# A change to a kernel

A Trainium2 kernel in raw Bass. Each change is traced through the code before it is run; then its result is given, and at the end why.

## The inputs

From the reference program:

~~~python
D_MODEL = 1024
BATCH = 1
SEQ = 256
DEPTH = 2
N_MEM = 256
HEAD_DIM = 64
ROT_DIM = HEAD_DIM // 4
ROPE_THETA = 500000.0
EPS = 1e-6
NEG_INF = -1e30
N_MIXERS = 3
A_HEADS = D_MODEL // HEAD_DIM
A_WIDTH = A_HEADS * HEAD_DIM
A_PATTERNS = ((128, 1), (512, 4), (2048, 16))
A_BLOCK = 64
B_HEADS = D_MODEL // (2 * HEAD_DIM)
B_WIDTH = B_HEADS * 2 * HEAD_DIM
B_QBLOCK = 128
C_HEADS = D_MODEL // HEAD_DIM
C_KV_HEADS = max(1, C_HEADS // 8)
C_GROUP = C_HEADS // C_KV_HEADS
C_Q_WIDTH = C_HEADS * HEAD_DIM
C_KV_WIDTH = C_KV_HEADS * HEAD_DIM
C_RADIUS = 128
C_BLOCK = 128
X_HEADS = 4
X_HEAD_DIM = D_MODEL // X_HEADS
_FF_RAW = -(-8 * D_MODEL // 3)
D_FF = -(-_FF_RAW // 256) * 256
N_A = len(range(0, DEPTH, N_MIXERS))
N_B = len(range(1, DEPTH, N_MIXERS))
N_C = len(range(2, DEPTH, N_MIXERS))
N_META = 16
DN_HEADS = 4
DN_DK = 128
DN_DV = 128
DN_KEY = DN_HEADS * DN_DK
DN_VAL = DN_HEADS * DN_DV
CONV_W = 4
CHUNK = 64
SA_HEADS = 8
SA_DH = 64
SA_W = SA_HEADS * SA_DH
def setup_inputs(seed=0):
    out = dict(first_inputs(seed))
    for name, value in second_inputs(seed + 1).items():
        if name != "x":
            out[name + "_2"] = value
    return out
def setup_inputs(seed=0):
    import zlib
    import numpy as np
    out = dict(_drawn_inputs(seed))
    spreads = {}
    factors = {'b_lam_q1': 5.668, 'dn_norm_g_2': 6.242, 'b_grp_2': 8.0, 'b_rtr_2': 4.083}
    for name, (base, spread) in spreads.items():
        noise = np.random.default_rng([zlib.crc32(name.encode()), seed]).standard_normal(out[name].shape)
        drawn = base * np.exp(spread * noise) if base else spread * noise
        out[name] = __import__('jax').numpy.asarray(drawn.astype(out[name].dtype))
    for name, factor in factors.items():
        out[name] = (out[name] * factor).astype(out[name].dtype)
    return out
~~~

## The kernel

This version passes the check below. Parts that the changes do not touch are left out, as marked.

~~~python
import math
from contextlib import ExitStack
import numpy as np
import concourse.bass as bass
from concourse import mybir
F32 = mybir.dt.float32
I32 = mybir.dt.int32
F32R = mybir.dt.float32r
U32 = mybir.dt.uint32
BF16 = mybir.dt.bfloat16
ALU = mybir.AluOpType
ACT = mybir.ActivationFunctionType
AX = mybir.AxisListType
P = 128
DM = 1024
KT = DM // P
S1 = 256
META = 16
# ... lines 19 to 21 left out
FT = DFF // P
HD = 64
# ... lines 24 to 26 left out
RAW, HIGH = 6, 4
# ... lines 28 to 54 left out
def tables():
    i = np.arange(128)
    one = {k: np.zeros((128, w), np.float32) for k, w in TABLES.items()}
    two = {k: np.zeros((128, w), np.float32) for k, w in TABLES2.items()}
# ... lines 59 to 100 left out
def build(nc, A, out):
    ctx = ExitStack()
    with ctx:
        def sb(name, shape, dt=F32, stack=ctx):
            return stack.enter_context(nc.sbuf_tensor(name, shape, dt))
        def sem(name):
            return ctx.enter_context(nc.semaphore(name))
# ... lines 108 to 110 left out
        def two_views(name, shape, stack=ctx):
# ... lines 112 to 122 left out
        uT, oT, sq, hT = (held(n) for n in range(4))
        tab1 = sb("tables1", [P, W1])
        ones = sb("ones", [P, P])
        eps6 = sb("eps6", [P, 1])
        gains = sb("gains", [P, 113 + 2 * 81])
        std = sb("std", [P, S2])
        rstd = sb("rstd", [P, S2])
        yT = sb("yT", [P, KT, S2])
        first = ExitStack()
        memn = sb("memn", [P, KT, S1], stack=first)
        probs = two_views("probs", [P, 3, 2, 2 * S1], stack=first)
        probsT = two_views("probsT", [P, 2, 2 * S1], stack=first)
# ... lines 135 to 140 stand in the diff
        qkv = two_views("qkv", [P, 3, KT * S1], stack=first)
        first.close()
        bays = ring[:, :, :].rearrange("p s n -> p (s n)").rearrange("p (b n) -> p b n", b=RAW + HIGH + 2)
        raw, high = bays[:, 0:RAW], bays[:, RAW:RAW + HIGH]
        uH, oH = (bays[:, RAW + HIGH + a].rearrange("p (k t) -> p k t", k=KT) for a in range(2))
        def r12(x):
            return bass.AP(tensor=twins[x.tensor.name], offset=x.offset, ap=x.ap)
        ident = tab1[:, O1["ident"][0]:O1["ident"][0] + P]
# ... lines 149 to 152 left out
        hx = hT[:, :, META:S2]
        qT = qkv[:, 0, :].rearrange("p (k t) -> p k t", k=KT)
        kT = qkv[:, 1, :].rearrange("p (k t) -> p k t", k=KT)
        vt = qkv[:, 2, :].rearrange("p (t n) -> p t n", t=2)
# ... lines 157 to 161 left out
        hid = qkv[:, :, :].rearrange("p a n -> p (a n)")[:, 0:FT * S1].rearrange("p (f t) -> p f t", f=FT)
        flat = lambda x: x[:, :, :].rearrange("p k t -> p (k t)")[:, 0:2 * DM].rearrange("p (t n) -> p t n", t=2)
        xin, memin, uT_flat = flat(yT), flat(oT), flat(uT)
        rmax = small[:, 0:12].rearrange("p (a c j) -> p a c j", a=3, c=2)
        nmax = small[:, 12:24].rearrange("p (a c j) -> p a c j", a=3, c=2)
        den = small[:, 24:36].rearrange("p (a c j) -> p a c j", a=3, c=2)
# ... lines 168 to 173 stand in the diff
        tab2 = sb("tables2", [P, W2], stack=second)
        small_w = sb("small_w", [P, KT, 144], stack=second)
        router_w = sb("router_w", [P, KT, 36], stack=second)
# ... lines 177 to 293 left out
        full = [sem(f"psum_full{b}") for b in range(BANKS)]
        free = [sem(f"psum_free{b}") for b in range(BANKS)]
# ... lines 296 to 305 left out
        x_in = sem("x_in")
        mem_in = sem("mem_in")
        x_ready = sem("x_ready")
# ... lines 309 to 315 stand in the diff
        q_raw = sem("q_raw")
        qk_ready = sem("qk_ready")
        xqk_raw = sem("xqk_raw")
        v_ready = sem("v_ready")
# ... lines 320 to 329 left out
        silu_ready = sem("silu_ready")
# ... lines 331 to 407 left out
        tiles = {}
        turn = [0]
        def take(*key, bank=None):
            if bank is None:
                bank = turn[0] % BANKS
                turn[0] += 1
            use[bank] += 1
            tiles[key] = (bank, use[bank])
# ... lines 416 to 422 left out
        def bay_chunk(key, src, last, k=KT):
            bay_of[key] = len(bay_order)
            bay_order.append((k, src, last))
        def chunk(key, parts, last, slot=None):
# ... lines 427 to 472 left out
        take("norm", 0)
        for l in range(DEPTH):
            kind = "AB"[l]
# ... lines 476 to 484 stand in the diff
                bay_chunk(("qk", l, g), cols(w_in, 256 * g, 256 * g + 256), ("qk", l, g))
            for c in range(4):
# ... lines 487 to 489 left out
            for g in range(4):
                take("mk", l, g)
                bay_chunk(("mk", l, g), cols(wkv, 256 * g, 256 * g + 256), ("mk", l, g))
                if kind == "B" and g == 0:
                    for c in range(4):
# ... lines 495 to 502 stand in the diff
                take("mv", l, c)
                bay_chunk(("mv", l, c), cols(wkv, 1024 + 256 * c, 1280 + 256 * c), ("mv", l, c))
            for g in range(4):
                take("xq", l, g)
                bay_chunk(("xq", l, g), cols(A["x_wq"][l], 256 * g, 256 * g + 256), ("xq", l, g))
# ... lines 508 to 525 stand in the diff
                        last = ("part", l, g, a)
                        parts_used[0] += 1
# ... lines 528 to 534 stand in the diff
        chunk_order.append(("second", None, None))
        PROJ = [("dq", 0), ("dk", 4), ("dv", 8), ("dz", 12)]
        INDEX, ROT = [("iq", 4), ("ik", 1)], [("sq", 4), ("sk", 4)]
# ... lines 538 to 558 left out
        def rot_tiles(which):
            names = [(nm, i) for nm, cnt in which for i in range(cnt)]
            base = 0 if which is INDEX else 5
# ... lines 562 to 746 left out
        def _(pe):
            def begin(*key):
                b, u = tiles[key]
                if u > 1:
                    pe.wait_ge(free[b], u - 1)
                return b
# ... lines 753 to 790 left out
            def sum_squares(n, sem_, base, groups, width):
                b = begin("norm", n)
                for k in range(KT):
                    if k % (KT // groups) == 0:
                        pe.wait_ge(sem_, base + k // (KT // groups) + 1)
# ... lines 796 to 801 stand in the diff
                    if what == "S":
                        for c in range(score_tiles(kind)):
                            b = begin("S", l, kind, m, c)
                            for j in range(2):
# ... lines 806 to 810 left out
                                else:
                                    ft, p0 = (m // 2, HD * (m % 2)) if kind == "A" else (m, HD * c)
# ... lines 813 to 825 left out
                    else:
                        pe.wait_ge(pt_ready, base_s + m + 1)
                        pT = probsT[:, m % 2, :]
                        if kind == "A":
                            p0 = HD * (m % 2)
# ... lines 831 to 846 left out
            for name, src, arrived in (("xT", xin, x_in), ("memT", memin, mem_in)):
                pe.wait_ge(arrived, 16)
# ... lines 849 to 862 left out
            def u_of(k):
                return r12(uH[:, k, :]), r12(uT[:, k, 0:S1])
            def o_src(k):
                return r12(oH[:, k, :]), r12(oT[:, k, 0:S1])
            for l in range(DEPTH):
# ... lines 868 to 891 stand in the diff
                pe.wait_ge(v_ready, 8 * l + 4)
                attention(l, kind)
                pe.wait_ge(mem_u, 4 * l + 4)
                for g in range(4):
                    project(("mk", l, g), u_of)
                    if kind == "B" and g == 0:
                        pe.wait_ge(sub_sq, 1)
                        for c in range(4):
                            b = begin("sub", c)
                            nc.tensor.matmul(ps[:, b, :].rearrange("p (a t) -> p a t", a=2), ones[:, :],
                                             sq[:, 2 * c:2 * c + 2, 0:S1], start=True, stop=True).then_inc(full[b], 1)
                if kind == "B":
                    pe.wait_ge(sub_done, 4)
                else:
# ... lines 906 to 917 stand in the diff
                pe.wait_ge(v_ready, 8 * l + 8)
                attention(l, "X")
# ... lines 920 to 931 stand in the diff
                        w = split_weights("d", l, g, a)
                        for nt in range(2):
                            for k in range(8 * a, min(8 * a + 8, FT)):
                                if g == 0 and nt == 0 and k % 2 == 0:
                                    pe.wait_ge(hid_ready, 11 * l + k // 2 + 1)
                                at = (k - 8 * a) * 256 + nt * P
                                last = split_products(ps[:, b, nt * S1:(nt + 1) * S1], [x[:, at:at + P] for x in w],
# ... lines 939 to 945 stand in the diff
            for k in range(KT):
                last = nc.tensor.transpose(ps[:, b, 16 * k:16 * k + 16], meta_rows[:, k * P:(k + 1) * P], ident[0:16, 0:16])
# ... lines 948 to 959 left out
            def sum_features(key, src, arrived, base, each=4):
                b = begin(*key)
                for k in range(KT):
                    if k % each == 0:
                        pe.wait_ge(arrived, base + k // each + 1)
                    last = nc.tensor.matmul(ps[:, b, 0:S2], ones[:, :], src[:, k, :], start=(k == 0), stop=(k == KT - 1))
# ... lines 966 to 972 stand in the diff
                pe.wait_ge(small_in, 48 * (l + 1))
                b = begin("sm", l)
# ... lines 975 to 998 left out
                for n, (t0, L, W) in enumerate(QUERY):
                    for h in range(SH):
                        p0 = HD * (h % 2)
# ... lines 1002 to 1008 left out
                for i in range(8):
                    pe.wait_ge(l2_sq, 8 * l + i + 1)
                    b = begin("l2", l, i)
                    nc.tensor.matmul(ps[:, b, 0:S2], ones[:, :], sq[:, i, :], start=True, stop=True).then_inc(full[b], 1)
# ... lines 1013 to 1016 left out
                def scores_of(g):
# ... lines 1018 to 1020 left out
                    for j in range(H):
                        p0 = HD * odd
# ... lines 1023 to 1084 left out
                    each_head(("vt", l, n), lambda b, h: nc.tensor.transpose(
                        ps[0:L, b, h * P:(h + 1) * P], cv_v[:, h, t0:t0 + L], ident))
# ... lines 1087 to 1281 left out
        def _(act):
            def filled(*key):
                b, u = tiles[key]
                act.wait_ge(full[b], u)
                return b
            split = [0]
            def high_until(last):
                while split[0] < len(bay_order):
                    n = split[0]
                    if last is not None and n >= HIGH and n - HIGH > max(i for i, c in enumerate(bay_order) if c[2] == last):
                        return
                    if last is None and n >= HIGH:
                        return
                    if n >= HIGH:
                        b, u = tiles[bay_order[n - HIGH][2]]
                        act.wait_ge(full[b], u)
                    act.wait_ge(bay_loaded[n % RAW], 16 * (n // RAW + 1))
# ... lines 1299 to 1331 stand in the diff
            def attention(l, kind):
                base = {"A": 0, "B": 20, "X": 16 if l == 0 else 28}[kind]
                scale = 1.0 / 16 if kind == "X" else 0.125
                n = items(kind)
                def exps(m):
                    act.wait_ge(max_ready, base + m + 1)
# ... lines 1338 to 1351 left out
                for m in range(n):
                    b = filled("T", l, kind, m)
                    nc.scalar.activation(probsT[:, m % 2, :], ps[:, b, :], ACT.Copy).then_inc(pt_ready, 1)
# ... lines 1355 to 1358 left out
            for c in range(4):
                b = filled("xT", c)
                nc.scalar.activation(hx[:, 2 * c:2 * c + 2, :], ps[:, b, :].rearrange("p (a t) -> p a t", a=2),
                                     ACT.Copy).then_inc(x_ready, 1)
# ... lines 1363 to 1369 left out
            nc.scalar.activation(gains[:, :], ps[:, b, 0:275], ACT.Copy).then_inc(gain_cols, 1)
            nc.scalar.drain().then_inc(free[b], 1)
            squares_of(memn, S1, pre_sq)
            norm_root(0)
# ... lines 1374 to 1383 stand in the diff
                    nc.scalar.activation(rope[:, :, :], rope[:, :, :], ACT.Sin).then_inc(rope_ready, 1)
                    act.wait_ge(lam_args, 1)
                    nc.scalar.activation(lam_parts[:, 2:4], lam_parts[:, 0:2], ACT.Exp).then_inc(lam_exp, 1)
                for g in range(8):
                    b = filled("qk", l, g)
                    dst = (qT if g < 4 else kT)[:, 2 * (g % 4):2 * (g % 4) + 2, :].rearrange("p a t -> p (a t)")
                    nc.scalar.activation(dst, ps[:, b, :], ACT.Copy).then_inc(q_raw, 1)
# ... lines 1391 to 1395 left out
                if kind == "B":
                    act.wait_ge(o_ready, O_DONE[(l, kind)])
                    for a in range(2):
                        ins = nc.scalar.activation(sq[:, 4 * a:4 * a + 4, 0:S1], oT[:, 4 * a:4 * a + 4, 0:S1], ACT.Square)
                    ins.then_inc(sub_sq, 1)
                for g in range(4):
                    b = filled("mk", l, g)
                    dst = kT[:, 2 * g:2 * g + 2, :].rearrange("p a t -> p (a t)")
                    nc.scalar.activation(dst, ps[:, b, :], ACT.Copy).then_inc(xqk_raw, 1)
                    nc.scalar.drain().then_inc(free[b], 1)
                    if kind == "B" and g == 0:
                        for c in range(4):
                            b = filled("sub", c)
                            nc.scalar.activation(yT[:, 2 * c:2 * c + 2, 0:S1], ps[:, b, :].rearrange("p (a t) -> p a t", a=2),
# ... lines 1410 to 1445 stand in the diff
            act.wait_ge(zeros2, 1)
            def copy_out(key, dst, src, sem_, **kw):
                b = filled(*key)
                nc.scalar.activation(dst, src(b), ACT.Copy, **kw).then_inc(sem_, 1)
# ... lines 1450 to 1452 left out
            for l in range(DEPTH):
# ... lines 1454 to 1456 left out
                nc.scalar.activation(tok[0:16, 2, :], ps[0:16, b, 32:48], ACT.Copy).then_inc(tok_ready, 1)
# ... lines 1458 to 1465 left out
                for n, (t0, L, W) in enumerate(QUERY):
                    for h in range(SH):
# ... lines 1468 to 1471 left out
                        nc.scalar.activation(relu_s[0:L, h % 2, 0:W], ps[0:L, b, 0:W], ACT.Relu, scale=0.125).then_inc(relu_ready, 1)
# ... lines 1473 to 1475 left out
                for i in range(4):
                    b = filled("c", l, 12 + i)
                    nc.scalar.activation(z_gate[:, i, :], ps[:, b, 0:S2], ACT.Silu).then_inc(free[b], 1)
                for i in range(12):
                    act.wait_ge(conv_acc, 12 * l + i + 1)
                    x = cv_qk[:, i, :] if i < 8 else cv_v[:, i - 8, :]
                    nc.scalar.activation(x, x, ACT.Silu).then_inc(conv_out, 1)
                    if i < 8:
                        nc.scalar.drain()
                        nc.scalar.activation(sq[:, i, :], x, ACT.Square).then_inc(l2_sq, 1)
                for i in range(8):
                    b = filled("l2", l, i)
                    nc.scalar.activation(yT[:, i, :], ps[:, b, 0:S2], ACT.Sqrt, bias=(eps128 if i < 4 else eps6)[:, :],
                                         scale=128.0 if i < 4 else 1.0).then_inc(l2_root, 1)
                    nc.scalar.drain().then_inc(free[b], 1)
                for what, nm, i, j in [t for t in rot_tiles(ROT) if t[0] == "proj"]:
                    copy_out(("proj", l, nm, i), dict(sq=qs, sk=ks)[nm][:, i, :], lambda b: ps[:, b, 0:S2], raw2,
                             scale=0.125 if nm == "sq" else 1.0)
                for n, (t0, L) in enumerate(TOK):
                    copy_out(("sv", l, n), vs[0:L, n, :], lambda b: ps[0:L, b, :], vs_ready)
                def exp_scores(g):
                    n, odd, c0, H = GROUPS[g]
                    W = QUERY[n][2]
                    b = filled("aS", l, g)
                    act.wait_ge(max2, 8 * l + g + 1)
                    for j in range(H if n < 2 else 1):
                        ins = nc.scalar.activation(probs2[:, g % 3, j * W:j * W + W], ps[:, b, j * W:j * W + W], ACT.Exp,
# ... lines 1503 to 1599 left out
            for t in range(2):
                for c in range(2):
                    b = filled("outT", t, c)
                    nc.scalar.activation(uT_flat[:, t, 512 * c:512 * c + 512], ps[:, b, :], ACT.Copy).then_inc(out_sb, 1)
        @block.gpsimd
        def _(pool):
            for n, (k, _, _) in enumerate(bay_order):
                pool.wait_ge(high_ready, n + 1)
                w = raw[:, n % RAW, 0:k * 256]
                nc.gpsimd.tensor_tensor(r12(w), w, r12(high[:, n % HIGH, 0:k * 256]).bitcast(F32), ALU.subtract).then_inc(rest_ready, 1)
# ... lines 1610 to 1643 left out
        def _(dve):
            def settle():
                nc.vector.drain()
            def filled(*key):
                b, u = tiles[key]
                dve.wait_ge(full[b], u)
                return b
            def over(x, n):
                return x.unsqueeze(1).broadcast_to([P, n, x.shape[-1]])
            def split_in_place(x, xh):
                settle()
                nc.vector.tensor_copy(r12(xh), x)
                settle()
                return nc.vector.tensor_tensor(r12(x), x, r12(xh).bitcast(F32), ALU.subtract)
            def split_out(x, xh, src):
                settle()
# ... lines 1660 to 1687 stand in the diff
                for k in (2 * c, 2 * c + 1):
                    nc.vector.tensor_scalar(uT[:, k, 0:S1], memn[:, k, :], gains[:, 48 + 8 * l + k:49 + 8 * l + k],
                                            None, ALU.mult)
                split_in_place(uT[:, 2 * c:2 * c + 2, 0:S1], uH[:, 2 * c:2 * c + 2, :]).then_inc(mem_u, 1)
            def attention(l, kind):
                base = {"A": 0, "B": 20, "X": 16 if l == 0 else 28}[kind]
                scale = 1.0 / 16 if kind == "X" else 0.125
                n = items(kind)
                def maxima(m):
                    settle()
                    for t in range(score_tiles(kind)):
# ... lines 1699 to 1701 left out
                        if kind == "A":
                            nc.vector.tensor_tensor(probs[:, s, c, :], src, maskA, ALU.add).then_inc(free[b], 1)
# ... lines 1704 to 1708 left out
                    nc.vector.tensor_scalar(nmax[:, s, c0:c + 1, :], rmax[:, s, c0:c + 1, :],
                                            -scale, None, ALU.mult).then_inc(max_ready, 1)
                def normalise(m):
# ... lines 1712 to 1714 left out
                    dve.wait_ge(exp_ready, base + m + 1)
# ... lines 1716 to 1720 left out
                    for j in range(2):
                        p = probs[:, s, c, j * S1:(j + 1) * S1]
                        ins = nc.vector.tensor_scalar(p, p, rden[:, s, c, j:j + 1], None, ALU.mult)
                    if kind == "B":
                        settle()
                        for j in range(2):
                            p = probs[:, s, 0, j * S1:(j + 1) * S1]
                            p1 = probs[:, s, 1, j * S1:(j + 1) * S1]
                            ins = nc.vector.scalar_tensor_tensor(out=p, in0=p1, scalar=rden[:, s, 1, j:j + 1], in1=p,
                                                                 op0=ALU.mult, op1=ALU.add)
                    ins.then_inc(p_ready, 1)
                def heads_out(m):
                    if kind == "A":
# ... lines 1734 to 1737 left out
                        split_out(oT[:, m // 2, 0:S1], oH[:, m // 2, :], ps[:, b, 0:S1]).then_inc(o_ready, 1)
                    elif kind == "B":
                        b = filled("V", l, kind, m)
                        nc.vector.tensor_copy(oT[:, m, 0:S1], ps[:, b, 0:S1]).then_inc(o_ready, 1)
# ... lines 1742 to 1758 left out
            nc.vector.memset(ones[:, :], 1.0).then_inc(memset_done, 1)
            nc.vector.memset(eps6[:, :], 1e-6).then_inc(memset_done, 1)
# ... lines 1761 to 1780 left out
            nc.vector.tensor_scalar(rope[:, 0, :], angle, math.pi, -math.pi, ALU.min, ALU.max).then_inc(rope_args, 1)
# ... lines 1782 to 1784 left out
            for a in range(2):
                ins = nc.vector.reduce_sum(lam_parts[:, a:a + 1], lamv[:, 2 * a, :], AX.X)
            ins.then_inc(lam_args, 1)
            dve.wait_ge(gain_cols, 1)
            dve.wait_ge(std_ready, 1)
            nc.vector.reciprocal(rstd[:, 0:S1], std[:, 0:S1]).then_inc(memn_ready, 1)
            settle()
            nc.vector.tensor_tensor(memn[:, :, :], memn[:, :, :], over(rstd[:, 0:S1], KT), ALU.mult)
            nc.vector.tensor_scalar(gains[:, 112:113], gains[:, 112:113], 1.0 - LAM_INIT, None, ALU.mult)
            dve.wait_ge(x_ready, 4)
# ... lines 1795 to 1817 stand in the diff
                        two = slice(2 * c, 2 * c + 2)
                        dve.wait_ge(sub_std, c + 1)
                        nc.vector.reciprocal(yT[:, two, 0:S1], yT[:, two, 0:S1])
                        settle()
# ... lines 1822 to 1841 stand in the diff
                return x.unsqueeze(2).broadcast_to([L, DH, w])
            def all_heads(x, L, w):
                return x.unsqueeze(1).broadcast_to([L, DH, w])
            b, u = tiles[("d", 1, 3)]
# ... lines 1846 to 1859 left out
            for l in range(DEPTH):
# ... lines 1861 to 1872 left out
                def rotate(which):
                    for what, nm, i, j in [t for t in rot_tiles(which) if t[0] == "rot2"]:
# ... lines 1875 to 1880 left out
                        nc.vector.tensor_tensor(x, x, rot2_tmp[:, :], ALU.add).then_inc(rot_done, 1)
# ... lines 1882 to 1890 left out
                nc.vector.tensor_tensor(g_tok[:, :, :], gate_x[:, :, :], over(neg_a[:, :], 3), ALU.mult).then_inc(gb_ready, 1)
# ... lines 1892 to 1938 left out
                def largest(g):
                    n, odd, c0, H = GROUPS[g]
                    W = QUERY[n][2]
# ... lines 1942 to 2238 left out
~~~

## The check

Each version is built for the chip and then run in the instruction-level simulator with its race detector on. The run must end, and the outputs must be finite and agree with the reference within bounds. A version can fail by a data race, a semaphore race, a deadlock, NaN or inf, wrong values, a read of memory that it has not written, or a refusal by the build. The simulator fills memory that was never written with NaN and refuses most reads of bytes that still belong to an earlier tile. The race detector takes semaphore waits and drains, with what follows from them, as order. Queue order serves between TensorE's matmuls and transposes, except in the row-tile case below; on another engine it does not order a compute instruction's write after an earlier compute instruction's read, whatever the distance. It also counts as data races, when nothing orders them, two engines on one PSUM bank and 32-partition quadrant, reads included; two matmuls from different row tiles of one tiling mode into one bank and quadrant; and two Pool instructions in which different Q7 cores both read or both write the same 16 partitions, the cores being counted from each operand's start partition. A wait on an engine's compute instruction covers its earlier compute instructions. Most reads of SBUF or PSUM bytes last written under another tensor's name are refused, padding included.

## Change 1, to the kernel above

~~~diff
--- before.py
+++ after.py
@@ -135,6 +135,9 @@
         rope = sb("rope", [P, 2, S1], stack=first)
         rot_tmp = sb("rot_tmp", [P, 2 * S1], stack=first)
         small = sb("small", [P, 64], stack=first)
+        rstd_u = sb("rstd_u", [P, S1], stack=first)
+        eps_u = sb("eps_u", [P, S1], stack=first)
+        rope_u = sb("rope_u", [P, 2, S1], stack=first)
         lamv = sb("lamv", [P, 4, HD], stack=first)
         pos_i = sb("pos_i", [P, S1], I32, stack=first)
         grows = sb("gain_rows", [P, 3, P], stack=first)
@@ -168,6 +171,7 @@
         rden = small[:, 36:48].rearrange("p (a c j) -> p a c j", a=3, c=2)
         lam = small[:, 48:49]
         lam_parts = small[:, 50:54]
+        rstd_tok = small[:, 54:56]
         h_rows = nc.dram_tensor("h_rows", (S2, DM), F32).ap()
         ps = ctx.enter_context(nc.psum_tensor("ps", [P, BANKS, BANK_W], F32))
         second = ExitStack()
@@ -309,7 +313,11 @@
         pre_sq = sem("pre_sq")
         post_sq = sem("post_sq")
         std_ready = sem("std_ready")
+        uh_ready = sem("uh_ready")
         u_ready = sem("u_ready")
+        late_ready = sem("late_ready")
+        g_ready = sem("g_ready")
+        rtok_ready = sem("rtok_ready")
         mem_u = sem("mem_u")
         memn_ready = sem("memn_ready")
         h_ready = sem("h_ready")
@@ -476,9 +484,11 @@
             w_in = A["a_w_in"][0] if l == 0 else A["b_w_in"][0]
             w_out = A["a_w_out"][0] if l == 0 else A["b_w_out"][0]
             n0 = 1 + 6 * l
-            take("norm", n0)
             for what, g in rotary_order():
                 take(what, l, g)
+                if (what, g) == ("qk", 0):
+                    take("norm", n0)
+            take("rtok", l)
             for c in range(4):
                 take("v", l, c)
             for g in range(8):
@@ -495,8 +505,9 @@
                         take("sub", c)
             for g in range(4):
                 take("o", l, g)
+                if g == 1:
+                    take("norm", n0 + 1)
                 bay_chunk(("o", l, g), cols(w_out, 256 * g, 256 * g + 256), ("o", l, g))
-            take("norm", n0 + 1)
             for c in range(4):
                 if c == 3:
                     take("norm", n0 + 2)
@@ -508,18 +519,22 @@
             plan_attention(l, "X")
             for g in range(4):
                 take("xo", l, g)
+                if g == 1:
+                    take("norm", n0 + 3)
                 bay_chunk(("xo", l, g), cols(A["x_wo"][l], 256 * g, 256 * g + 256), ("xo", l, g))
-            take("norm", n0 + 3)
-            take("norm", n0 + 4)
             gu = A["w_gate_up"][l]
             for c in range(11):
                 take("g", l, c)
                 take("u", l, c)
+                if c == 0:
+                    take("norm", n0 + 4)
                 bay_chunk(("g", l, c), cols(gu, 256 * c, 256 * c + 256), ("g", l, c))
                 bay_chunk(("u", l, c), cols(gu, DFF + 256 * c, DFF + 256 * c + 256), ("u", l, c))
             wd = A["w_down"][l]
             for g in range(4):
                 take("d", l, g)
+                if g == 1:
+                    take("norm", n0 + 5)
                 for a in range(3):
                     last = ("d", l, g)
                     if a < 2:
@@ -528,7 +543,6 @@
                         tiles[last] = (BANKS, parts_used[0])
                     k0, k1 = 8 * a, min(8 * a + 8, FT)
                     bay_chunk(("d", l, g, a), cols(wd[P * k0:P * k1], 256 * g, 256 * g + 256), last, k1 - k0)
-            take("norm", n0 + 5)
         last_tile = [("d", 1, 3)] * SLOTS
         slot_loads = [16 * len(range(b, len(bay_order), RAW)) for b in range(RAW)]
         take("metaT")
@@ -796,6 +810,16 @@
                     last = nc.tensor.matmul(ps[:, b, 0:width], ones[:, :], sq[:, k, 0:width],
                                             start=(k == 0), stop=(k == KT - 1))
                 last.then_inc(full[b], 1)
+            def sum_branch(n, base, g, eps_row=False):
+                b = begin("norm", n) if g == 0 else tiles[("norm", n)][0]
+                if eps_row and g == 0:
+                    nc.tensor.matmul(ps[:, b, 0:S1], ones[0:1, :], eps_u[0:1, :], start=True, stop=False)
+                pe.wait_ge(post_sq, base + g + 1)
+                for k in (2 * g, 2 * g + 1):
+                    last = nc.tensor.matmul(ps[:, b, 0:S1], ones[:, :], sq[:, k, 0:S1],
+                                            start=(k == 0 and not eps_row), stop=(k == KT - 1))
+                if g == 3:
+                    last.then_inc(full[b], 1)
             def attention(l, kind):
                 base_s = {"A": 0, "B": 20, "X": 16 if l == 0 else 28}[kind]
                 for what, m in attention_order(kind):
@@ -868,24 +892,30 @@
                 kind = "AB"[l]
                 n0 = 1 + 6 * l
                 p0 = 1 + 3 * l
-                def u_tiles(p):
+                def u_tiles(p, of):
                     seen = set()
                     def src(k):
                         if k % 2 == 0 and k not in seen:
                             seen.add(k)
                             pe.wait_ge(u_ready, 4 * p + k // 2 + 1)
-                        return u_of(k)
+                        return of(k)
                     return src
-                sum_squares(n0, pre_sq, 2 * p0, 2, S1)
-                src = u_tiles(p0 - 1)
+                src = u_tiles(p0 - 1, u_of)
                 for what, g in rotary_order():
                     if what == "qk":
                         project(("qk", l, g), src)
+                        if g == 0:
+                            sum_squares(n0, pre_sq, 2 * p0, 2, S1)
                     else:
                         pe.wait_ge(q_raw, 8 * l + g + 1)
                         b = begin("rot", l, g)
                         qk = (qT if g < 4 else kT)[:, 2 * (g % 4):2 * (g % 4) + 2, :].rearrange("p a t -> p (a t)")
                         nc.tensor.matmul(ps[:, b, :], rot1, qk, start=True, stop=True).then_inc(full[b], 1)
+                pe.wait_ge(late_ready, p0)
+                b = begin("rtok", l)
+                for t in range(2):
+                    last = nc.tensor.transpose(ps[:, b, t * P:(t + 1) * P], rstd_u[:, t * P:(t + 1) * P], ident)
+                last.then_inc(full[b], 1)
                 for c in range(4):
                     project_values(("v", l, c))
                 pe.wait_ge(qk_ready, 8 * l + 8)
@@ -906,12 +936,15 @@
                     pe.wait_ge(o_ready, 8)
                 for g in range(4):
                     project(("o", l, g), o_src)
-                sum_squares(n0 + 1, post_sq, 4 * (3 * l), 4, S1)
+                    if g:
+                        sum_branch(n0 + 1, 12 * l, g - 1)
                 for c in range(4):
                     if c == 3:
                         sum_squares(n0 + 2, pre_sq, 2 * (p0 + 1), 2, S1)
                     project_values(("mv", l, c))
-                src = u_tiles(p0)
+                    if c == 0:
+                        sum_branch(n0 + 1, 12 * l, 3)
+                src = u_tiles(p0, o_src)
                 for g in range(4):
                     project(("xq", l, g), src)
                 pe.wait_ge(xqk_raw, 8 * l + 8)
@@ -920,12 +953,16 @@
                 pe.wait_ge(o_ready, O_DONE[(l, "X")])
                 for g in range(4):
                     project(("xo", l, g), o_src)
-                sum_squares(n0 + 3, post_sq, 4 * (3 * l + 1), 4, S1)
-                sum_squares(n0 + 4, pre_sq, 2 * (p0 + 2), 2, S1)
-                src = u_tiles(p0 + 1)
+                    if g:
+                        sum_branch(n0 + 3, 12 * l + 4, g - 1)
+                sum_branch(n0 + 3, 12 * l + 4, 3)
+                src = u_tiles(p0 + 1, u_of)
                 for c in range(11):
                     project(("g", l, c), src)
                     project(("u", l, c), src)
+                    if c == 0:
+                        sum_squares(n0 + 4, pre_sq, 2 * (p0 + 2), 2, S1)
+                pe.wait_ge(late_ready, p0 + 2)
                 for g in range(4):
                     b = begin("d", l, g)
                     for a in range(3):
@@ -939,7 +976,9 @@
                                                       (r12(hidH(k)[:, 0, :]), r12(hid[:, k, :])),
                                                       start=(k == 0 and nt == 0), stop=(k == FT - 1 and nt == 1))
                         last.then_inc(full[b] if a == 2 else full[BANKS], 1)
-                sum_squares(n0 + 5, post_sq, 4 * (3 * l + 2), 4, S1)
+                    if g:
+                        sum_branch(n0 + 5, 12 * l + 8, g - 1, True)
+                sum_branch(n0 + 5, 12 * l + 8, 3, True)
             pe.wait_ge(const2_in[0], 16 * 9)
             pe.wait_ge(meta_in, 16)
             b = begin("metaT")
@@ -966,7 +1005,7 @@
                 last.then_inc(full[b], 1)
             for l in range(DEPTH):
                 if l == 0:
-                    pe.wait_ge(h_ready, 12)
+                    pe.wait_ge(h_ready, 24)
                     pe.wait_ge(meta_ready, 1)
                 else:
                     pe.wait_ge(ln_done, 2)
@@ -1299,33 +1338,52 @@
                     w = bay_order[n][0] * 256
                     nc.scalar.activation(r12(high[:, n % HIGH, 0:w]), raw[:, n % RAW, 0:w], ACT.Copy).then_inc(high_ready, 1)
                     split[0] += 1
-            def squares_of(src, width, sem_, arrived=None):
+            def squares_of(src, width, sem_):
                 for a in range(2):
-                    if arrived is not None:
-                        act.wait_ge(h_ready, arrived + a + 1)
                     nc.scalar.activation(sq[:, 4 * a:4 * a + 4, 0:width], src[:, 4 * a:4 * a + 4, :],
                                          ACT.Square).then_inc(sem_, 1)
             def root(key, width, scale, eps, dst):
                 b = filled(*key)
                 nc.scalar.activation(dst, ps[:, b, 0:width], ACT.Sqrt, bias=eps, scale=scale).then_inc(free[b], 1)
-            def norm_root(n):
-                root(("norm", n), S1, 1.0 / DM, eps6[:, :], std[:, 0:S1])
+            def norm_root(n, in_sum=False):
+                if in_sum:
+                    b = filled("norm", n)
+                    nc.scalar.activation(std[:, 0:S1], ps[:, b, 0:S1], ACT.Sqrt, scale=1.0 / DM).then_inc(free[b], 1)
+                else:
+                    root(("norm", n), S1, 1.0 / DM, eps6[:, :], std[:, 0:S1])
                 nc.scalar.drain().then_inc(std_ready, 1)
+            def high_of_h(col, arrived, dst):
+                for k in range(KT):
+                    if arrived is not None and k % 2 == 0:
+                        act.wait_ge(h_ready, arrived + k // 2 + 1)
+                    ins = nc.scalar.activation(r12(dst[:, k, :]), hx[:, k, :], ACT.Copy, scale=gains[:, col + k:col + k + 1])
+                    if k % 2:
+                        ins.then_inc(uh_ready, 1)
             def value_out(name, l, c):
                 b = filled(name, l, c)
-                nc.scalar.activation(vt[:, :, 256 * c:256 * c + 256], ps[:, b, :].rearrange("p (t n) -> p t n", t=2),
-                                     ACT.Copy).then_inc(v_ready, 1)
+                if name == "v":
+                    if c == 0:
+                        act.wait_ge(rtok_ready, l + 1)
+                    for t in range(2):
+                        ins = nc.scalar.activation(vt[:, t, 256 * c:256 * c + 256], ps[:, b, t * S1:(t + 1) * S1], ACT.Copy,
+                                                   scale=rstd_tok[:, t:t + 1])
+                    ins.then_inc(v_ready, 1)
+                else:
+                    nc.scalar.activation(vt[:, :, 256 * c:256 * c + 256], ps[:, b, :].rearrange("p (t n) -> p t n", t=2),
+                                         ACT.Copy).then_inc(v_ready, 1)
                 nc.scalar.drain().then_inc(free[b], 1)
                 high_until((name, l, c))
-            def branch_out(name, l):
+            def branch_out(name, l, col):
                 for g in range(4):
                     if name == "d":
                         for a in range(2):
                             high_until(("part", l, g, a))
                     b = filled(name, l, g)
                     y = ps[:, b, :].rearrange("p (a t) -> p a t", a=2)
-                    nc.scalar.activation(yT[:, 2 * g:2 * g + 2, 0:S1], y, ACT.Copy)
                     nc.scalar.activation(sq[:, 2 * g:2 * g + 2, 0:S1], y, ACT.Square).then_inc(post_sq, 1)
+                    for a in range(2):
+                        nc.scalar.activation(yT[:, 2 * g + a, 0:S1], y[:, a, :], ACT.Copy,
+                                             scale=gains[:, col + 2 * g + a:col + 2 * g + a + 1])
                     nc.scalar.drain().then_inc(free[b], 1)
                     if g < 3:
                         high_until((name, l, g))
@@ -1374,10 +1432,13 @@
             for l in range(DEPTH):
                 kind = "AB"[l]
                 n0 = 1 + 6 * l
-                squares_of(hx, S1, pre_sq, 6 * l - 2 if l else None)
+                high_of_h(8 * l, 12 * l if l else None, uH)
+                squares_of(hx, S1, pre_sq)
                 if l == 0:
                     high_until(None)
                     act.wait_ge(memn_ready, 1)
+                else:
+                    high_until(("d", 0, 3))
                 norm_root(n0)
                 if l == 0:
                     act.wait_ge(rope_args, 1)
@@ -1410,36 +1471,39 @@
                                                  ACT.Sqrt, bias=eps6[:, :], scale=1.0 / P).then_inc(sub_std, 1)
                             nc.scalar.drain().then_inc(free[b], 1)
                     high_until(("mk", l, g))
-                branch_out("o", l)
+                branch_out("o", l, 16 + 8 * l)
+                high_until(("o", l, 3))
+                value_out("mv", l, 0)
                 norm_root(n0 + 1)
-                high_until(("o", l, 3))
-                for c in range(4):
+                high_of_h(32 + 8 * l, 12 * l, oH)
+                squares_of(hx, S1, pre_sq)
+                for c in range(1, 4):
                     value_out("mv", l, c)
-                    if c == 1:
-                        squares_of(hx, S1, pre_sq, 6 * l)
                     if c == 2:
                         norm_root(n0 + 2)
                 for g in range(4):
-                    b = filled("xq", l, g)
-                    dst = qT[:, 2 * g:2 * g + 2, :].rearrange("p a t -> p (a t)")
-                    nc.scalar.activation(dst, ps[:, b, :], ACT.Copy).then_inc(xqk_raw, 1)
-                    nc.scalar.drain().then_inc(free[b], 1)
+                    b, u = tiles[("xq", l, g)]
+                    act.wait_ge(full[b], u)
                     high_until(("xq", l, g))
                 attention(l, "X")
-                branch_out("xo", l)
+                branch_out("xo", l, 64 + 8 * l)
                 norm_root(n0 + 3)
+                high_of_h(80 + 8 * l, 12 * l + 4, uH)
+                squares_of(hx, S1, pre_sq)
                 high_until(("xo", l, 3))
-                squares_of(hx, S1, pre_sq, 6 * l + 2)
-                norm_root(n0 + 4)
                 for c in range(11):
-                    b = filled("g", l, c)
-                    nc.scalar.activation(hid[:, 2 * c:2 * c + 2, :], ps[:, b, :].rearrange("p (a t) -> p a t", a=2),
-                                         ACT.Silu).then_inc(silu_ready, 1)
-                    nc.scalar.drain().then_inc(free[b], 1)
+                    if c == 0:
+                        b, u = tiles[("g", l, 0)]
+                        act.wait_ge(full[b], u)
+                        high_until(("g", l, 0))
+                        norm_root(n0 + 4)
+                    act.wait_ge(g_ready, 11 * l + c + 1)
+                    nc.scalar.activation(hid[:, 2 * c:2 * c + 2, :], hid[:, 2 * c:2 * c + 2, :], ACT.Silu).then_inc(silu_ready, 1)
                     high_until(("g", l, c))
-                branch_out("d", l)
-                norm_root(n0 + 5)
-                high_until(("d", l, 3))
+                branch_out("d", l, 96 + 8 * l)
+                norm_root(n0 + 5, True)
+                if l == 1:
+                    high_until(("d", l, 3))
             b = filled("metaT")
             nc.scalar.activation(hT[:, :, 0:META], ps[:, b, 0:128].rearrange("p (k t) -> p k t", k=KT), ACT.Copy).then_inc(meta_ready, 1)
             nc.scalar.drain().then_inc(free[b], 1)
@@ -1660,28 +1724,37 @@
                 nc.vector.tensor_copy(r12(xh), src)
                 settle()
                 return nc.vector.tensor_tensor(r12(x), src, r12(xh).bitcast(F32), ALU.subtract)
-            def pre_norm(n, col):
+            def rest_of_h(p, col, q, dst, dst_h):
+                dve.wait_ge(uh_ready, 4 * p + q + 1)
+                for k in (2 * q, 2 * q + 1):
+                    ins = nc.vector.scalar_tensor_tensor(out=r12(dst[:, k, 0:S1]), in0=hx[:, k, :], scalar=gains[:, col + k:col + k + 1],
+                                                         in1=r12(dst_h[:, k, :]).bitcast(F32), op0=ALU.mult, op1=ALU.subtract)
+                ins.then_inc(u_ready, 1)
+            def late_norm(n):
+                dve.wait_ge(std_ready, n + 1)
+                nc.vector.reciprocal(rstd_u[:, :], std[:, 0:S1])
+                nc.vector.scalar_tensor_tensor(out=eps_u[:, :], in0=std[:, 0:S1], scalar=DM * 1e-6, in1=std[:, 0:S1],
+                                               op0=ALU.mult, op1=ALU.mult)
+                nc.vector.drain().then_inc(late_ready, 1)
+            def post_norm(n, rest=None):
                 settle()
                 dve.wait_ge(std_ready, n + 1)
                 nc.vector.reciprocal(rstd[:, 0:S1], std[:, 0:S1])
                 settle()
-                for a in range(0, KT, 2):
-                    for k in (a, a + 1):
-                        nc.vector.scalar_tensor_tensor(out=uT[:, k, 0:S1], in0=hx[:, k, :], scalar=gains[:, col + k:col + k + 1],
-                                                       in1=rstd[:, 0:S1], op0=ALU.mult, op1=ALU.mult)
-                    split_in_place(uT[:, a:a + 2, 0:S1], uH[:, a:a + 2, :]).then_inc(u_ready, 1)
-            def post_norm(n, col):
-                settle()
-                dve.wait_ge(std_ready, n + 1)
-                nc.vector.reciprocal(rstd[:, 0:S1], std[:, 0:S1])
-                settle()
-                for a in range(2):
-                    half = slice(4 * a, 4 * a + 4)
-                    for k in range(4 * a, 4 * a + 4):
-                        nc.vector.scalar_tensor_tensor(out=yT[:, k, 0:S1], in0=yT[:, k, 0:S1], scalar=gains[:, col + k:col + k + 1],
-                                                       in1=rstd[:, 0:S1], op0=ALU.mult, op1=ALU.mult)
+                def scaled(q):
+                    two = slice(2 * q, 2 * q + 2)
+                    nc.vector.tensor_tensor(yT[:, two, 0:S1], yT[:, two, 0:S1], over(rstd[:, 0:S1], 2), ALU.mult)
+                scaled(0)
+                for q in range(4):
+                    two = slice(2 * q, 2 * q + 2)
+                    if q < 3:
+                        scaled(q + 1)
                     settle()
-                    nc.vector.tensor_tensor(hx[:, half, :], hx[:, half, :], yT[:, half, 0:S1], ALU.add).then_inc(h_ready, 1)
+                    nc.vector.tensor_tensor(hx[:, two, :], hx[:, two, :], yT[:, two, 0:S1], ALU.add).then_inc(h_ready, 1)
+                    if rest is not None and q > 0:
+                        rest_of_h(*rest[0:2], q - 1, *rest[2:])
+                if rest is not None:
+                    rest_of_h(*rest[0:2], 3, *rest[2:])
             def memory_input(l, c):
                 b, u = tiles[("v", l, 3)]
                 dve.wait_ge(full[b], u)
@@ -1795,23 +1868,32 @@
             for l in range(DEPTH):
                 kind = "AB"[l]
                 n0 = 1 + 6 * l
-                pre_norm(n0, 8 * l)
+                if l == 0:
+                    for q in range(4):
+                        rest_of_h(0, 0, q, uT, uH)
+                late_norm(n0)
                 if l == 0:
                     dve.wait_ge(rope_ready, 1)
                     dve.wait_ge(lam_exp, 1)
                     nc.vector.tensor_tensor(lam, lam_parts[:, 2:3], lam_parts[:, 3:4], ALU.subtract)
                     settle()
                     nc.vector.tensor_scalar(lam, lam, LAM_INIT, None, ALU.add)
+                settle()
+                nc.vector.tensor_tensor(rope_u[:, :, :], rope[:, :, :], over(rstd_u[:, :], 2), ALU.mult)
+                settle()
                 for g in range(8):
                     b = filled("rot", l, g)
                     qk = (qT if g < 4 else kT)[:, 2 * (g % 4):2 * (g % 4) + 2, :]
                     tmp = rot_tmp[:, :].rearrange("p (a t) -> p a t", a=2)
-                    nc.vector.tensor_tensor(tmp, ps[:, b, :].rearrange("p (a t) -> p a t", a=2), over(rope[:, 1, :], 2),
+                    nc.vector.tensor_tensor(tmp, ps[:, b, :].rearrange("p (a t) -> p a t", a=2), over(rope_u[:, 1, :], 2),
                                             ALU.mult).then_inc(free[b], 1)
-                    nc.vector.tensor_tensor(qk, qk, over(rope[:, 0, :], 2), ALU.mult)
+                    nc.vector.tensor_tensor(qk, qk, over(rope_u[:, 0, :], 2), ALU.mult)
                     settle()
                     nc.vector.tensor_tensor(qk, qk, tmp, ALU.add).then_inc(qk_ready, 1)
                     settle()
+                b = filled("rtok", l)
+                nc.vector.tensor_copy(rstd_tok, ps[:, b, 0:2 * P].rearrange("p (t n) -> p t n", t=2)[:, :, 0]).then_inc(rtok_ready, 1)
+                nc.vector.drain().then_inc(free[b], 1)
                 attention(l, kind)
                 if kind == "B":
                     for c in range(4):
@@ -1822,20 +1904,29 @@
                         nc.vector.scalar_tensor_tensor(out=oT[:, two, 0:S1], in0=oT[:, two, 0:S1], scalar=gains[:, 112:113],
                                                        in1=yT[:, two, 0:S1], op0=ALU.mult, op1=ALU.mult)
                         split_in_place(oT[:, two, 0:S1], oH[:, two, :]).then_inc(sub_done, 1)
-                post_norm(n0 + 1, 16 + 8 * l)
-                filled("mv", l, 3)
-                pre_norm(n0 + 2, 32 + 8 * l)
+                p0 = 1 + 3 * l
+                post_norm(n0 + 1, (p0, 32 + 8 * l, oT, oH))
+                late_norm(n0 + 2)
+                for g in range(4):
+                    b = filled("xq", l, g)
+                    nc.vector.tensor_tensor(qT[:, 2 * g:2 * g + 2, :], ps[:, b, :].rearrange("p (a t) -> p a t", a=2), over(rstd_u[:, :], 2),
+                                            ALU.mult).then_inc(xqk_raw, 1)
+                    nc.vector.drain().then_inc(free[b], 1)
                 attention(l, "X")
-                post_norm(n0 + 3, 64 + 8 * l)
-                pre_norm(n0 + 4, 80 + 8 * l)
+                post_norm(n0 + 3, (p0 + 1, 80 + 8 * l, uT, uH))
+                late_norm(n0 + 4)
                 for c in range(11):
+                    h2 = hid[:, 2 * c:2 * c + 2, :]
+                    b = filled("g", l, c)
+                    nc.vector.tensor_tensor(h2, ps[:, b, :].rearrange("p (a t) -> p a t", a=2), over(rstd_u[:, :], 2),
+                                            ALU.mult).then_inc(g_ready, 1)
+                    nc.vector.drain().then_inc(free[b], 1)
                     dve.wait_ge(silu_ready, 11 * l + c + 1)
                     b = filled("u", l, c)
-                    h2 = hid[:, 2 * c:2 * c + 2, :]
                     nc.vector.tensor_tensor(h2, h2, ps[:, b, :].rearrange("p (a t) -> p a t", a=2), ALU.mult)
                     nc.vector.drain().then_inc(free[b], 1)
                     split_in_place(h2, hidH(2 * c, 2)).then_inc(hid_ready, 1)
-                post_norm(n0 + 5, 96 + 8 * l)
+                post_norm(n0 + 5, (p0 + 2, 8, uT, uH) if l == 0 else None)
             def h4(b, L0, L1):
                 return heads(ps[:, b, :])[0:L0, :, 0:L1]
             def per_head(x, L, w):
~~~

### Trace

1. Inventory of the diff, in its order.
- SBUF: `rstd_u`, `eps_u`, `rope_u` (1, 1 and 2 KiB per partition) join the `first` stack; `rstd_tok` is `small[:, 54:56]`.
- Semaphores: `uh_ready`, `late_ready`, `g_ready`, `rtok_ready`.
- Tile plan: `norm` n0 moves behind `qk` 0, `rtok` is added, `norm` n0+1, n0+3 and n0+5 move behind branch chunk 1, and n0+4 moves behind the first `u`.
- PE: `sum_branch` splits the post sums over the four chunks and `u_tiles` takes a source. A `rtok` transpose pair is added, as are waits on `late_ready`. The final wait is `h_ready` 24.
- ACT: `squares_of` loses its waits and `high_of_h` takes them. `value_out` scales by `rstd_tok`, `branch_out` applies gains, `norm_root` can omit eps, and the xq copy and the gate's PSUM read leave ACT.
- DVE: `rest_of_h`, `late_norm` and a quarter-wise `post_norm` are new; there is also `rope_u`, the `rstd_tok` copy, and the xq and gate multiplies.

2. Space and views. `small` has 64 columns, `lam_parts` ends at 54, and `rstd_tok` is 54:56, so there is no overlap. Growth is 4 KiB in the first stack; the total cannot be formed from the printed lines.

3. Does the mathematics hold? q and k are linear in u, so the per-token `rstd_u` can enter through `rope_u`. v is token-major and receives `rstd_tok` per partition. xq is multiplied directly. The gate gets `rstd_u` before Silu, while the up half stays unscaled, so the down output y' equals y·std. The post sum then needs eps·std²: `eps_u` is DM·1e-6·std², added by the one-row matmul, and `norm_root(n0 + 5, True)` divides by DM without bias. The result is std·sqrt(mean y² + eps), which cancels the factor. This is right.

4. The open `norm` group. For branch `o`, takes run o0, o1, norm, o2, o3, mv0. PE runs o0, o1, `sum_branch` 0 (`begin`), o2, branch 1, o3, branch 2, mv0, branch 3. These are separate banks, and the start flag appears only once, at k=0 or at the eps row. The Trainium skill's PSUM page makes `first_mm` clear only its own bank and quadrants, so the interleaved matmuls in other banks leave the partial sum alone. The K=1 matmul sits in row 0 ahead of full-height ones, which is not a pair of different row tiles of one mode.

5. Does ACT hang in layer 0? After `branch_out("o")`, `high_until(("o", l, 3))` splits through four chunks past o3, so mv0 has its weights. `value_out("mv", l, 0)` precedes `norm_root(n0 + 1)`, and PE's last branch sum needs only `post_sq` 4, already given. For the MLP, ACT waits for g0, refills, and then takes `norm_root(n0 + 4)`; DVE's `late_norm` follows and then `g_ready` 1. No cycle.

6. Overwrites in layer 0. `high_of_h(32, 0, oH)` overwrites oH after ACT has seen `full` of o3, so PE's reads are done. `rest_of_h` writes oT behind `uh_ready`, which inherits that order. uH is rewritten after mv3 is filled. yT is rewritten in `branch_out("xo")` after ACT waited `h_ready` 4, which DVE signals after its last add has read yT. `rstd_u` is rewritten after several `settle` or drain calls. std is rewritten only behind `memn_ready`, `h_ready` or attention and gate traffic that follows the drain in `late_norm`. These close.

7. `late_ready` counts. Layer 0 gives 1, 2, 3; PE waits p0 = 1 and p0+2 = 3. Layer 1 would give 4, 5, 6 with waits 4 and 6. They match.

8. `h_ready` counts. `post_norm` now increments once per quarter: `hx[:, two, :] ... .then_inc(h_ready, 1)`, four times per call. Layer 0 has three calls: n0+1 gives 1–4, n0+3 gives 5–8, n0+5 gives 9–12. Six calls give 24, agreeing with `pe.wait_ge(h_ready, 24)`. The old constants agree at two per call: six calls gave 12, and the old start of layer 1 used base `6 * l - 2` = 4, waiting for 5 and 6.
ACT's waits are `h_ready >= arrived + k // 2 + 1`:
- `high_of_h(32 + 8 * l, 12 * l, oH)` at l=0: 1–4, the first call. Correct.
- `high_of_h(80 + 8 * l, 12 * l + 4, uH)` at l=0: 5–8, the second call. Correct.
- `high_of_h(8 * l, 12 * l if l else None, uH)` at l=1: base 12, so 13–16. The third call of layer 0 ends at 12. The doubled old base would be 12·1−4 = 8.

9. Can anything supply increment 13? Question: may DVE reach layer 1's first `post_norm` without ACT? The last call of layer 0 is `post_norm(n0 + 5, (p0 + 2, 8, uT, uH))` with p0+2 = 3. After the adds for q=0 and q=1 it calls `rest_of_h(3, 8, 0, uT, uH)`, whose first line is `dve.wait_ge(uh_ready, 4 * p + q + 1)`, that is 13. `uh_ready` is raised only in `high_of_h`, four per pass: the initial pass gives 4, the oH pass 8, the MLP pass 12. Number 13 comes from layer 1's first pass at k=1, behind ACT's wait for `h_ready` 13 at k=0.

10. State at the stop. DVE has issued two adds of the third call, so `h_ready` is 10, and it waits for `uh_ready` 13 with 12 present. ACT waits for `h_ready` 13. PE waits for `u_ready` 4·3+1 = 13 for `qk` of layer 1, which DVE raises only in the blocked `rest_of_h`. Even if DVE were past its waits, `h_ready` would stop at 12 until layer 1's attention had run on PE. The final count of 24 leaves no spare increment in unseen lines.

11. Correction check on ACT's position: is it already past this wait by an earlier route? No. `norm_root(n0 + 5, True)` is followed at l=0 by no refill, and `high_of_h(8, 12, uH)` is the next call. Its first instruction is the wait.

12. Ranking. The cycle ACT (`h_ready` 13) → DVE (`uh_ready` 13) → ACT is met on every schedule at the boundary between the layers. Layer 0 showed no earlier race, unwritten read or illegal operand in the printed lines. The forecast is a run that stops with ACT, DVE and PE all waiting.

Verdict before the run: it deadlocks (chance of passing: 3 in 100).

### Result

The version deadlocked.

~~~text
DeadlockException: Deadlock detected!
simulate(): machine quiescent with 65 timeline(s) still parked — deadlock:
  core 0 I-14155: parked on SemWait { wait: SyncWait { sync_type: semaphore, id: 152, ant_name: Some("h_ready"), wait_mode: sem_ge_imm, wait_value: Some(13), wait_reg: None }, receive_overhead_ns: 8 }
  core 0 I-15954: parked on SemWait { wait: SyncWait { sync_type: semaphore, id: 132, ant_name: Some("high_ready"), wait_mode: sem_ge_imm, wait_value: Some(70), wait_reg: None }, receive_overhead_ns: 35 }
[cut]
~~~

## Trying a fix

Steps 8 to 10 found this fault. The `h_ready` 13 wait is ACT's, from base `12 * l` at l=1; `high_ready` 70 is Pool waiting behind stopped ACT, and the rest is cut. The first pass needs counts 9 to 12; the other two bases fit.

~~~diff
--- before.py
+++ after.py
@@ -1433,5 +1433,5 @@
                 kind = "AB"[l]
                 n0 = 1 + 6 * l
-                high_of_h(8 * l, 12 * l if l else None, uH)
+                high_of_h(8 * l, 12 * l - 4 if l else None, uH)
                 squares_of(hx, S1, pre_sq)
                 if l == 0:
~~~

At l=1 ACT now waits for 9 to 12, one per quarter that DVE adds, and `uh_ready` 13 follows 9, so DVE's first `rest_of_h` can proceed. The later bases 12 and 16 match layer 1's first two calls, and the total stays 24. Layer 1 and the second program now run for the first time under this change; a left-out wait on an old count, or a hidden race there, is the remaining risk, judged smaller than the odds of passing. Chance of passing: 77 in 100.

The patched version passed the check.

The run confirms that base `12 * l - 4` closes the deadlock and that the whole kernel then passes the check, the later layer included; the patched version was not run on a chip. The patch cures the fault: each wait still covers the quarter that ACT reads, so it gives up no part of the change and adds no order. The counts show no other printed base to mend.

## Why change 1 failed

A wait on a cumulative semaphore may ask only for increments that do not depend on anything the waiter does after that wait. The code's own counts give the bound: a pass that reads call n's quarters has base 4·(n − 1). Before the change the base `6 * l - 2` followed the same rule with two increments per call, so ACT waited for the call just ending. By the same semaphore arithmetic a chip would hang too (not run).

The trace in hindsight. The forecast was right. Step 8 decided it by comparing where the third call's count ends with what ACT asks for, and steps 9 and 10 closed the cycle through `uh_ready`. The message shows ACT's wait; the waits of DVE and PE remain the trace's deduction. Step 10's claim that 24 "leaves no spare increment in unseen lines" does not follow: a wait for at least 24 sets no upper limit on the count. The patched version's passing run shows only that no unseen increment breaks a wait in the check. Step 2 left the space total open, and the result settles it: the version built and ran. The patched version's run showed none of the faults that steps 4 to 7 ruled out.

To carry over. When a change alters how many increments a call gives a cumulative semaphore, recompute every base from the calls that come before the one whose data the waiter reads, especially across a layer boundary, and check that the awaited increment does not depend on anything the waiter does after the wait.
